# A change to a kernel

A Trainium2 kernel in raw Bass. Each change is traced through the code before it is run; then its result is given, and at the end why.

## The inputs

From the reference program:

~~~python
D_MODEL = 1024
BATCH = 1
SEQ = 256
DEPTH = 2
GROUP_WIDTH = D_MODEL // 2
D_MIX = 3 * GROUP_WIDTH
ATTN_HEADS = 4
ATTN_HEAD_DIM = GROUP_WIDTH // (2 * ATTN_HEADS)
Q_BLOCK = 128
SSD_HEAD_DIM = 64
SSD_HEADS = GROUP_WIDTH // SSD_HEAD_DIM
SSD_GROUPS = 2
SSD_STATE = 128
SSD_CONV = 4
SSD_CHUNK = 128
SSD_XBC = GROUP_WIDTH + 2 * SSD_GROUPS * SSD_STATE
SC_WIDTH = GROUP_WIDTH
SC_CONV = 3
D_FF = 2816
N_EXPERTS = 8
TOP_K = 2
D_FF_EXPERT = 3584
MOE_BLOCK = 256
EPS = 1e-6
QK_WIDTH = ATTN_HEADS * 2 * ATTN_HEAD_DIM
IN_WIDTHS = (QK_WIDTH, QK_WIDTH, ATTN_HEADS * 2 * ATTN_HEAD_DIM,
             GROUP_WIDTH, SSD_XBC, SSD_HEADS,
             SC_WIDTH, SC_WIDTH, SC_WIDTH)
IN_COLS = sum(IN_WIDTHS)
IN_SPLITS = tuple(int(v) for v in np.cumsum(IN_WIDTHS)[:-1])
kernel_name = 'hymba_style_diffattn_ssd_shortconv_moe'
~~~

The reference program's inputs, by name, type and shape:

~~~text
x: float32 [1, 256, 1024]
c: float32 [1, 1024]
w_mod: float32 [2, 1024, 6144]
b_mod: float32 [2, 6144]
norm_mix_pre: float32 [2, 1024]
norm_mix_post: float32 [2, 1024]
norm_ffn_pre: float32 [2, 1024]
norm_ffn_post: float32 [2, 1024]
w_in: float32 [2, 1024, 4616]
w_out: float32 [2, 1536, 1024]
lambda_qk: float32 [2, 4, 64]
attn_subln: float32 [2, 128]
ssd_conv_w: float32 [2, 4, 1024]
ssd_conv_b: float32 [2, 1024]
ssd_dt_bias: float32 [2, 8]
ssd_a_log: float32 [2, 8]
ssd_d: float32 [2, 8]
ssd_norm: float32 [2, 512]
sconv_w: float32 [2, 3, 512]
ffn_w1: float32 [1, 1024, 2816]
ffn_w3: float32 [1, 1024, 2816]
ffn_w2: float32 [1, 2816, 1024]
moe_router: float32 [1, 1024, 8]
moe_w1: float32 [1, 8, 1024, 3584]
moe_w3: float32 [1, 8, 1024, 3584]
moe_w2: float32 [1, 8, 3584, 1024]
~~~

## The kernel

This version passes the check below. Parts that the changes do not touch are left out, as marked.

~~~python
import math
from contextlib import ExitStack
import concourse.bass as bass
from concourse import mybir
ALU = mybir.AluOpType
ACT = mybir.ActivationFunctionType
AX = mybir.AxisListType
F32 = mybir.dt.float32
F32R = mybir.dt.float32r
I32 = mybir.dt.int32
U32 = mybir.dt.uint32
P = 128
EPS = 1e-6
NEG = -1e30
D = 1024
SEQ = 256
DEPTH = 2
GW = D // 2
HEADS = 4
HD = GW // (2 * HEADS)
SH, SP_, SG, SN = 8, 64, 2, 128
XBC = GW + 2 * SG * SN
SCONV, CCONV = 3, 4
FF = 2816
NE = 8
FE = 3584
KT = D // P
TT = SEQ // P
NM = 6 * KT
OFF = dict(q=0, k=GW, v=2 * GW, z=3 * GW, xbc=4 * GW, dt=4 * GW + XBC)
OFF["gb"] = OFF["dt"] + SH
OFF["gc"] = OFF["gb"] + GW
OFF["u"] = OFF["gc"] + GW
SLOT = 2048
RING = 6
STAGES = 3
JSTAGES = 6
LEAD = 3
FCH = 512
NCH = FE // FCH
JOB_SLOTS = NCH * 6
EXTRA = 4
COL_RANK = [NE - 1, 0, 0, 3, 4, 5, 6, 1, 2]
COL_BIG, COL_SMALL, COL_LOOP = 1, 3, 7
NCOL = len(COL_RANK) + EXTRA
SMALL = 64
NSMALL = 4
NOTHER = NE - 2 - NSMALL
LOOP_MIN, LOOP_MAX = 1 + NOTHER, 1 + NOTHER + EXTRA
G_SLOTS = (1 + NSMALL) * JOB_SLOTS
NQ = FF // 256
NMOD = NM // 2
FIRST_MOD = 2 * KT // 2
PE_MODS = (1, 3, 5)
OUTS = [("xbc", 0), ("xbc", 1), ("xbc", 2), ("xbc", 3), ("q", 0), ("k", 0), ("v", 0), ("v", 1),
        ("q", 1), ("k", 1), ("gc", 0), ("u", 0), ("gb", 0), ("gc", 1), ("u", 1), ("gb", 1),
        ("z", 0), ("z", 1)]
NOUT = len(OUTS)
TOKEN_MAJOR = ("v", "z")
WOUT_ORDER = [4, 5, 0, 1, 2, 3]
MIX_STEP = [1, 2, 3, 3, 4, 4]
NU = HEADS * TT
BESIDE = {
    0: [("dt", 0)], 2: [("cum", 0)], 5: [("tok", 0)],
    6: [("sc", 0)],
    7: [("pt", 0), ("sc", 1), ("decay", 0)],
    8: [("pv", 0), ("pt", 1), ("sc", 2)],
    9: [("pv", 1), ("pt", 2), ("sc", 3), ("ssd", 0)],
    10: [("pv", 2), ("pt", 3), ("sc", 4), ("decay", 1)],
    11: [("pv", 3), ("pt", 4), ("sc", 5)],
    12: [("pv", 4), ("pt", 5), ("sc", 6), ("ssd", 1)],
    13: [("pv", 5), ("pt", 6), ("sc", 7)],
    14: [("pv", 6), ("pt", 7)],
    15: [("pv", 7)],
    17: [("attT", 0)],
}
BEHIND = {
    0: [("dt_sp", 0), ("conv", 0)], 1: [("conv_out", 0), ("conv", 1)], 2: [("conv_out", 1), ("cum_sub", 0), ("conv", 2)],
    3: [("conv_out", 2), ("conv", 3)], 4: [("conv_out", 3), ("tile", 0)],
    5: [("tok_out", 0)],
    6: [("exp", 0), ("pd", 0), ("tile", 1)],
    7: [("pt_out", 0), ("exp", 1), ("dec_exp", 0), ("pd", 1), ("dec_cb", 0), ("tile", 2)],
    8: [("pt_out", 1), ("pv_out", 0), ("exp", 2), ("pd", 2), ("tile", 3)],
    9: [("pt_out", 2), ("pv_out", 1), ("exp", 3), ("pd", 3), ("y", 0), ("tile", 4)],
    10: [("pt_out", 3), ("pv_out", 2), ("exp", 4), ("dec_exp", 1), ("pd", 4), ("dec_cb", 1), ("tile", 5)],
    11: [("pt_out", 4), ("pv_out", 3), ("exp", 5), ("pd", 5), ("tile", 6)],
    12: [("pt_out", 5), ("pv_out", 4), ("exp", 6), ("pd", 6), ("y", 1), ("tile", 7)],
    13: [("pt_out", 6), ("pv_out", 5), ("exp", 7), ("pd", 7), ("sconv", 0)],
    14: [("pt_out", 7), ("pv_out", 6), ("sconv_split", 0)],
    15: [("pv_out", 7), ("att_ss", 0), ("sconv", 1)],
    16: [("attnorm", 0), ("sconv_split", 1)],
    17: [("zy", 0), ("attmix", 0), ("ssdnorm", 0)],
}
WITHIN = {0: [("ssdn", 0), ("tile", 8)], 1: [("tile", 9)], 2: [("ssdT", 0), ("tile", 10)], 3: [("tile", 11)]}
TILES = {"mix0": [(0, i) for i in range(8, 20)],
         "ffn": [(0, i) for i in range(20, 24)] + [(1, i) for i in range(15)],
         "mix1": [(1, i) for i in range(15, 24)]}
LATE = TILES["mix0"][8:]
SUM_AT = [6, 8, 9, 10, 11, 12, 13, 14, 16]
LATE_SUM_AT = [2, 3, 4, 4]
FINS = {(0, 0): (0, 8), (0, 1): (8, 16), (0, 2): (16, 20), (0, 3): (20, 24),
        (1, 0): (0, 15), (1, 1): (15, 24)}
def group():
    small = []
    for c in range(NSMALL * NCH):
        small += [("S", "w1", c, 0), ("S", "w1", c, 1), ("S", "w3", c, 0), ("S", "w3", c, 1)]
        if c:
            small += [("S", "w2", c - 1, 0), ("S", "w2", c - 1, 1)]
    small += [("S", "w2", NSMALL * NCH - 1, 0), ("S", "w2", NSMALL * NCH - 1, 1)]
    slots = []
    for ch in range(NCH):
        behind = [3, 1 if ch == 0 else 3, 6, 6, 3, 3] if ch < NCH - 1 else [6, 6, 6, 6, 2, 0]
        for (kind, half), n in zip([("w1", 0), ("w1", 1), ("w3", 0), ("w3", 1), ("w2", 0), ("w2", 1)], behind):
            slots.append(("B", kind, ch, half))
            slots += small[:n]
            del small[:n]
    assert not small and len(slots) == G_SLOTS
    return slots
GROUP = group()
AT = {slot: g for g, slot in enumerate(GROUP)}
LAST_C = NSMALL * NCH - 1
def steps_at(*steps):
    table = {}
    for g, step in steps:
        table.setdefault(min(g, G_SLOTS - 1), []).append(step)
    return table
def s_at(c):
    return max(AT["S", "w3", c, 1], AT["S", "w2", c - 1, 1] if c else 0)
def b_at(ch):
    return AT["B", "w3", ch, 1] + 3
def sum_at(j):
    return AT["S", "w2", NCH * j + NCH - 1, 1]
def lag(c):
    return 1 if c == LAST_C else 2
def half_order(ch):
    return (1, 0) if ch == NCH - 1 else (0, 1)
PLACES_C = 22
CS, BS = range(NSMALL * NCH), range(NCH)
GROUP_PE = steps_at(*[(s_at(c), ("sT", c)) for c in CS], *[(s_at(NCH * j - 1), ("rows", j)) for j in range(1, NSMALL)],
                    *[(b_at(ch), ("bT", ch)) for ch in BS], *[(sum_at(j) + 3, ("sum", j)) for j in range(NSMALL - 1)],
                    (s_at(PLACES_C), ("places", 0)), (sum_at(NSMALL - 1), ("next", 0)),
                    (G_SLOTS, ("sum", NSMALL - 1)))
GROUP_ACT = steps_at((2, ("y0", 0)),
                     *[(AT["S", "w1", c, 1] + 2, ("s1", c)) for c in CS], *[(AT["S", "w3", c, 1] + 2, ("s3", c)) for c in CS],
                     *[(s_at(c) + lag(c), ("silu", c)) for c in CS], *[(s_at(NCH * j - 1) + 2, ("rows", j)) for j in range(1, NSMALL)],
                     *[(s_at(c) + lag(c) + 1, ("hi", c)) for c in CS],
                     *[(AT["B", "w1", ch, 1] + 2, ("bsilu", ch)) for ch in BS], *[(b_at(ch) + 2, ("bhi", ch)) for ch in BS],
                     *[(sum_at(j) + 2, ("raw", j)) for j in range(NSMALL - 1)],
                     *[(sum_at(j) + 5, ("sum", j)) for j in range(NSMALL - 1)],
                     (G_SLOTS, ("next", 0)), (G_SLOTS, ("raw", NSMALL - 1)))
GROUP_DVE = steps_at(*[(s_at(c) + lag(c), ("act", c)) for c in CS], *[(s_at(NCH * j - 1) + 2, ("rows", j)) for j in range(1, NSMALL)],
                     *[(s_at(c) + lag(c) + 1, ("lo", c)) for c in CS],
                     *[(AT["B", "w3", ch, 1] + 2, ("bact", ch)) for ch in BS], *[(b_at(ch) + 2, ("blo", ch)) for ch in BS],
                     *[(AT["B", "w2", ch, 1] + 2, ("bsum", ch)) for ch in BS],
                     (14, ("gates", 0)), (50, ("back", 0)),
                     (s_at(PLACES_C - 2) + 2, ("select", 0)), (s_at(PLACES_C) + 2, ("places", 0)),
                     (G_SLOTS, ("next", 0)))
def by_pe(l, i):
    return l == 0 and i in PE_MODS
def schedule():
    s = []
    staged = [DEPTH * (NOUT + len(WOUT_ORDER)) + 3 * NQ]
    def split(l=0):
        if staged[0]:
            staged[0] -= 1
            s.append(("split", l, 0))
    def mods(l, a, b):
        for i in range(a, b):
            if by_pe(l, i):
                continue
            s.append(("mod", l, i))
            if by_pe(l, i + 1):
                s.append(("pemod", l, i + 1))
            s.append(("modcol", l, i))
    mods(0, 0, FIRST_MOD // 2)
    s.append(("xn", 0, 0))
    mods(0, FIRST_MOD // 2, FIRST_MOD)
    s.append(("params", 0, 0))
    split()
    s.append(("modfin", 0, 0))
    for l in range(DEPTH):
        if l:
            s.append(("xn", l, 0))
        s.append(("norm", l, 0))
        tiles = TILES["mix%d" % l]
        def steps(names):
            for name, j in names:
                s.append(("mod",) + tiles[j] if name == "tile" else (name, l, j))
        for i in range(NOUT):
            if i == 0:
                for _ in range(1 if l else LEAD - 1):
                    split()
            s.append(("out", l, i))
            steps(BESIDE.get(i, []))
            split(l)
            if l == 0 and i == 0:
                s.append(("lam", 0, 0))
            s.extend(("modcol",) + tiles[m] for m, at in enumerate(SUM_AT) if at == i and (l or m < 8))
            steps(BEHIND.get(i, []))
            if i == SUM_AT[8 if l else 7]:
                s.append(("modfin", l, 1))
            if l and i == 14:
                steps([("tile", 8)])
        for n in range(len(WOUT_ORDER)):
            if n == 5:
                s.append(("grow", l, 0))
                if l:
                    s.append(("grow", l, 1))
            s.append(("wout", l, n))
            if n < len(WOUT_ORDER) - 1:
                split(l)
            if l == 0:
                s.extend(("modcol",) + tiles[8 + m] for m, at in enumerate(LATE_SUM_AT) if at == n)
            steps(one for one in WITHIN.get(n, []) if one[0] != "tile" or l == 0)
        if l == 0:
            s.append(("modfin", l, 2))
        s.append(("post", l, 0))
        s.append(("xn", l, 1))
        s.append(("norm", l, 1))
        split(l)
        if l == 0:
            tiles = TILES["ffn"]
            made = summed = 0
            for q in range(NQ + 1):
                for step in (("up", q), ("gate", q), ("down", q - 1)):
                    if step[1] not in range(NQ):
                        continue
                    if step == ("down", NQ - 1):
                        s.append(("grow", l, 1))
                        s.append(("modfin", 1, 0))
                    s.append((step[0], l, step[1]))
                    if step != ("down", NQ - 1):
                        split(l)
                    done = 3 * q + ("up", "gate", "down").index(step[0])
                    if summed < made and done >= min(5 * summed // 3 + 3, 3 * NQ - 1):
                        s.append(("modcol",) + tiles[summed])
                        summed += 1
                        if tiles[summed - 1] == (0, NMOD - 1):
                            s.append(("modfin", 0, 3))
                    if made < len(tiles) and done >= 5 * made // 3:
                        s.append(("mod",) + tiles[made])
                        made += 1
            assert summed == len(tiles)
            s.append(("post", l, 1))
    return s
RMS = ["pre_mix", "ssd", "attn", "post_mix", "pre_ffn", "post_ffn"]
WIDE = ["pre_mix", "post_mix", "pre_ffn", "post_ffn"]
RMS_OF = dict(pre_mix=D, ssd=GW // SG, attn=2 * HD, post_mix=D, pre_ffn=D, post_ffn=D)
def lam_init(layer):
    return 0.8 - 0.6 * math.exp(-0.3 * layer)
def build(nc, x, c, w_mod, b_mod, norm_mix_pre, norm_mix_post, norm_ffn_pre, norm_ffn_post,
          w_in, w_out, lambda_qk, attn_subln, ssd_conv_w, ssd_conv_b, ssd_dt_bias,
          ssd_a_log, ssd_d, ssd_norm, sconv_w, ffn_w1, ffn_w3, ffn_w2,
          moe_router, moe_w1, moe_w3, moe_w2, out):
    def k_rows(w, k0, nk, col, n):
        return w.rearrange("(t p) n -> p t n", p=P)[:, k0:k0 + nk, col:col + n]
    def out_slot(l, i):
        kind, half = OUTS[i]
        if kind in TOKEN_MAJOR:
            return k_rows(w_in[l], half * 4, 4, OFF[kind], 512)
        return k_rows(w_in[l], 0, KT, OFF[kind] + 256 * half, 256)
    SCHED = schedule()
    of_step = {"out": out_slot,
               "wout": lambda l, n: k_rows(w_out[l], 2 * WOUT_ORDER[n], 2, 0, D),
               "up": lambda l, q: k_rows(ffn_w1[0], 0, KT, q * 256, 256),
               "gate": lambda l, q: k_rows(ffn_w3[0], 0, KT, q * 256, 256),
               "down": lambda l, q: k_rows(ffn_w2[0], 2 * q, 2, 0, D)}
    staged_src = [of_step[name](l, i) for name, l, i in SCHED if name in of_step]
    ND = len(staged_src)
    staged_at = {step: k for k, step in enumerate(one for one in SCHED if one[0] in of_step)}
    stream = []
    n_mod = n_pe = n_st = 0
    for name, l, i in SCHED:
        if name == "mod":
            stream.append(("mod", n_mod, k_rows(w_mod[l], 0, KT, i * 256, 256)))
            n_mod += 1
        elif name == "pemod":
            stream.append(("pemod", n_pe, k_rows(w_mod[l], 0, KT, i * 256, 256)))
            n_pe += 1
        elif name == "split":
            stream.append(("split", n_st, staged_src[n_st]))
            n_st += 1
    NS = len(stream)
    stream_of = [n for n, (kind, _, _) in enumerate(stream) if kind == "split"]
    stream_of_mod = [n for n, (kind, _, _) in enumerate(stream) if kind == "mod"]
    stream_of_pe = [n for n, (kind, _, _) in enumerate(stream) if kind == "pemod"]
    assert n_st == ND and all(kind == "split" for kind, _, _ in stream[-RING:])
    JOB = []
    for _ch in range(NCH + 1):
        if _ch < NCH:
            JOB += [("w1", _ch, 0), ("w1", _ch, 1), ("w3", _ch, 0), ("w3", _ch, 1)]
        if _ch:
            JOB += [("w2", _ch - 1, 0), ("w2", _ch - 1, 1)]
    assert len(JOB) == JOB_SLOTS and JOB_SLOTS % RING == 0 and JOB_SLOTS % JSTAGES == 0
    def slot_of(kind, ch):
        return JOB.index((kind, ch, 1))
    w1_v = moe_w1[0].rearrange("e (t p) n -> e p t n", p=P)
    w3_v = moe_w3[0].rearrange("e (t p) n -> e p t n", p=P)
    w2_v = moe_w2[0].rearrange("e (t p) n -> e p t n", p=P)
    def job_source(e, kind, ch, half):
        if kind == "w2":
            return w2_v[bass.ds(e, 1), :, ch * 4 + half * 2:ch * 4 + half * 2 + 2, :].rearrange("e p t n -> (e p) t n")
        v = w1_v if kind == "w1" else w3_v
        return v[bass.ds(e, 1), :, half * 4:half * 4 + 4, ch * FCH:(ch + 1) * FCH].rearrange("e p t n -> (e p) t n")
    with ExitStack() as ctx:
        def sb(name, shape, dt=F32, stack=ctx):
            return stack.enter_context(nc.sbuf_tensor(name, shape, dt))
        def sem(name):
            return ctx.enter_context(nc.semaphore(name))
# ... lines 310 to 367 left out
        PADX = CCONV - 1
        PADU = SCONV - 1
# ... lines 370 to 391 left out
        e_sb = m("e_sb", [P, 2, 2, SEQ])
        pd = m("pd", [P, 2, SEQ])
        ptT = m("ptT", [P, 2, SEQ])
        dtr, dta, dte_, dtu, dtl, dtz, dtv, dA, acum, nacum = (m(n, [P, TT, SH]) for n in (
# ... lines 396 to 451 left out
        h_rows = nc.dram_tensor("tokens", (SEQ, D), F32, kind="Internal").ap()
        y_rows = nc.dram_tensor("moe_rows", ((NCOL + 1) * P, D), F32, kind="Internal").ap()
        ps = ctx.enter_context(nc.psum_tensor("ps", [P, 8, 512], F32))
        def pair(b):
            return ps[:, b:b + 2, :].rearrange("p b n -> p (b n)")
        def mod_bank(l, i):
            if (l, i) in LATE:
                return 6
            return 3 if l and (l, i) in TILES["ffn"] else 2
        mod_order = [(l, i) for name, l, i in SCHED if name == "modcol"]
        assert mod_order == [(l, i) for name, l, i in SCHED if name == "mod"]
        FIN_AT = {fin: n + 1 for n, fin in enumerate((l, i) for name, l, i in SCHED if name == "modfin")}
        SSDB = 3
        DTC, ACC, ALC, CBC = 0, 16, 32, 256
        def norm_bank(l, s, g):
            return (0, 1, 4, 5)[g] if (l, s) == (1, 0) else 4 + g
        def grow_bank(l, i):
            return 4 if i == 0 else 6 if l else 0
        LGB, RB = 2, 3
        UPB, GATEB, TPB, YB = 0, 1, 2, 4
        XB, IDXB = [3, 6], 7
        SUP, SGATE = 6, 7
        def ahead(job):
            return 0 if isinstance(job, int) else job * JOB_SLOTS + G_SLOTS
        def ahead_landed(job):
            return 0 if isinstance(job, int) else job * (16 * JOB_SLOTS // RING) + 16 * G_SLOTS // RING
        PART = SLOT // 2
        def parts_of(i, job=0):
            here = 0 if isinstance(job, int) else job * (2 * JOB_SLOTS) + 2 * G_SLOTS
            return [here + (ND + 2 * i + part + 1) for part in range(2)]
        def columns(part):
            return slice(part * PART, (part + 1) * PART)
        GN, GD = NS + JOB_SLOTS, ND + JOB_SLOTS
# ... lines 485 to 535 left out
        vn_ready = sem("vn_ready")
        ssdT = sem("ssdT")
        sconv_ready = sem("sconv_ready")
        mixh_ready = sem("mixh_ready")
# ... lines 540 to 544 left out
        pt_done = sem("pt_done")
        pt_ready = sem("pt_ready")
        pv_done = sem("pv_done")
        pv_out = sem("pv_out")
        on_ready = sem("on_ready")
        attT = sem("attT")
# ... lines 551 to 598 left out
        def through(name, l, i):
            return staged_at[name, l, i] + 1
        def rq(l, name):
            return l * len(RMS) + RMS.index(name)
        def block_of(l, name, t):
            return TT * (len(WIDE) * l + WIDE.index(name)) + t + 1
        def col(tile, row):
            return pcol[:, tile * P + row:tile * P + row + 1]
        def cols(tile, row, n):
            return pcol[:, tile * P + row:tile * P + row + n]
        ROW_BMOD = 8
        GAIN = {"pre_mix": 0, "post_mix": 16, "pre_ffn": 32, "post_ffn": 48}
        ROW_CW = 64
        ROW_CB, ROW_SW, ROW_SN, ROW_AS = 0, 16, 40, 48
        DT_BIAS, A_LOG, D_SKIP = range(3)
        NOUT_Z = OUTS.index(("z", 1)) + 1
        NOUT_V = OUTS.index(("v", 1)) + 1
        NOUT_GB = OUTS.index(("gb", 1)) + 1
# ... lines 617 to 627 left out
            def load_expert(job, e):
                for i, (kind, ch, half) in enumerate(JOB):
                    s = (NS + i) % RING
                    sp.wait_ge(st_used, ahead(job) + (ND + i - RING + 1))
                    src = job_source(e, kind, ch, half)
                    sp.dma_start(ring[:, s, :].rearrange("p (a b) -> p a b", a=src.shape[1]),
                                 src).then_inc(landed[s], 16)
# ... lines 635 to 652 left out
        def _(pool):
# ... lines 654 to 674 left out
            def serve_rms(l, name, n):
                r = rq(l, name)
                pool.wait_ge(ss_ready, 2 * l + (1 if name == "attn" else 2))
                nc.gpsimd.tensor_scalar(msq[:, r, 0:n], sumsq[:, r, 0:n], 1.0 / RMS_OF[name], EPS, ALU.mult, ALU.add)
                nc.gpsimd.drain()
                nc.gpsimd.tensor_tensor(rstd[:, r, 0:n], msq[:, r, 0:n], neghalf[:, 0:n],
                                        ALU.pow).then_inc(rstd_ready, 1)
            def serve_blocks(l, name):
                r = rq(l, name)
                for t in range(TT):
                    pool.wait_ge(xs_ready, block_of(l, name, t))
                    nc.gpsimd.tensor_scalar(msq[:, r, t:t + 1], sumsq[:, r, t:t + 1], 1.0 / D, EPS, ALU.mult, ALU.add)
                    nc.gpsimd.drain()
                    nc.gpsimd.tensor_tensor(rstd[:, r, t:t + 1], msq[:, r, t:t + 1], neghalf[:, 0:1],
                                            ALU.pow).then_inc(xr_ready, 1)
            pool.wait_ge(c_ready, 1)
            for name, l, i in SCHED:
                if name == "xn":
                    serve_blocks(l, ("pre_mix", "pre_ffn")[i])
                elif name == "ssdn":
                    serve_rms(l, "ssd", TT * SG)
                elif name == "att_ss":
                    serve_rms(l, "attn", TT * HEADS)
# ... lines 698 to 706 left out
            def fetch():
                pool.indirect_dma_start(xg[:], None, h_rows[:, :], bass.IndirectOffsetOnAxis(ap=xidx[:, 0:1], axis=0)
                                        ).then_inc(xg_landed, 16)
# ... lines 710 to 747 left out
        def _(act):
# ... lines 749 to 751 left out
            loads = [(0, ROW_BMOD, b_mod.rearrange("l (t p) -> (l t) p", p=P)),
# ... lines 753 to 760 left out
                     (2, ROW_AS, attn_subln)]
            for tile, row, src in loads:
                act.dma_start(praw[row:row + src.shape[0], tile, :], src).then_inc(par_landed, 16)
            for i, v in enumerate((ssd_dt_bias, ssd_a_log, ssd_d)):
                act.dma_start(small[:, i, :], v.rearrange("l h -> (l h)").partition_broadcast(P)).then_inc(par_landed, 16)
# ... lines 766 to 773 left out
            def squares(l, name, parts, scratch):
                r = rq(l, name)
                for i, a in enumerate(parts):
                    if i and i % len(scratch) == 0:
                        nc.scalar.drain()
                    nc.scalar.activation(scratch[i % len(scratch)], a, ACT.Square, accum_out=sumsq[:, r, i:i + 1])
                nc.scalar.drain().then_inc(ss_ready, 1)
            def square_block(l, name, t, a):
                nc.scalar.activation(xn[:, t, :], a, ACT.Square, accum_out=sumsq[:, rq(l, name), t:t + 1])
                nc.scalar.drain().then_inc(xs_ready, 1)
# ... lines 784 to 799 left out
            for name, l, i in SCHED:
# ... lines 801 to 852 left out
                elif name == "ssdnorm":
                    act.wait_ge(v_ready, l + 1)
                    squares(l, "ssd", [ytok[:, t, g * 256:(g + 1) * 256] for t in range(TT) for g in range(SG)],
                            [cacc[:, j, :] for j in range(2)])
                elif name == "sconv_split":
                    act.wait_ge(sconv_ready, 2 * l + i + 1)
                    nc.scalar.copy(sc_hi[:, 2 * i:2 * i + 2, :], gbT[:, 2 * i:2 * i + 2, :]).then_inc(mixh_ready, 1)
                elif name == "exp":
                    n = P * (i % TT + 1)
                    act.wait_ge(sm_ready, NU * l + i + 1)
# ... lines 863 to 866 left out
                    nc.scalar.drain().then_inc(e_ready, 1)
                elif name == "pt_out":
                    n = P * (i % TT + 1)
                    act.wait_ge(pt_done, NU * l + i + 1)
                    nc.scalar.copy(ptT[:, i % 2, 0:n], ps[:, 7, 0:n]).then_inc(pt_ready, 1)
                elif name == "pv_out":
                    h, t = i // TT, i % TT
                    r = rq(l, "attn")
# ... lines 875 to 877 left out
                    nc.scalar.activation(cacc[:, 1, 0:P], o, ACT.Square, scale=er[:, i % 2, 0:1],
                                         accum_out=sumsq[:, r, t * HEADS + h:t * HEADS + h + 1])
                    nc.scalar.drain().then_inc(pv_out, 1)
                elif name == "att_ss":
                    nc.scalar.drain().then_inc(ss_ready, 1)
                elif name == "attmix":
                    act.wait_ge(attT, l + 1)
                    for t in range(TT):
                        nc.scalar.activation(att_hi[:, :, t * P:(t + 1) * P],
                                             ps[:, 6 + t, :].rearrange("p (h n) -> p h n", h=HEADS),
                                             ACT.Identity, scale=subc[:, l:l + 1]).then_inc(mixh_ready, 1)
                elif name == "ssdT":
                    act.wait_ge(ssdT, l + 1)
                    for j in range(4):
                        last = nc.scalar.activation(h_hi[:, 4 + j, :], pair(4)[:, j * SEQ:(j + 1) * SEQ], ACT.Identity,
# ... lines 893 to 917 left out
            def gathered_hi(job, banks=XB):
                for g in range(2):
                    act.wait_ge(xt_done, job * 2 + (g + 1))
                    nc.scalar.copy(xe_hi[:, 4 * g:4 * g + 4, :],
                                   ps[:, banks[g], :].rearrange("p (k n) -> p k n", k=4)).then_inc(xh_ready, 1)
            def gathered_small(n):
                act.wait_ge(gx_done, n)
                nc.scalar.copy(sx[:, :, 0:SMALL], ps[:, SGATE, :].rearrange("p (k n) -> p k n", k=KT)).then_inc(gx_hi, 1)
            def gathered_big(n, x_hi):
                for g in range(2):
                    act.wait_ge(gx_done, n + g)
                    nc.scalar.copy(x_hi[:, 4 * g:4 * g + 4, :],
                                   ps[:, XB[g], :].rearrange("p (k n) -> p k n", k=4)).then_inc(gx_hi, 1)
            def split_of(job, i):
                n = NS + i
                act.wait_ge(landed[n % RING], ahead_landed(job) + 16 * (n // RING + 1))
                act.wait_ge(st_used, ahead(job) + (ND + i - JSTAGES + 1))
                for part in map(columns, range(2)):
                    nc.scalar.copy(jst_hi[i % JSTAGES][:, part], ring[:, n % RING, part]).then_inc(hi_ready, 1)
# ... lines 937 to 950 left out
                def split(i):
                    split_of(job, i)
                def silu(ch):
                    act.wait_ge(st_used, ahead(job) + (ND + slot_of("w1", ch) + 1))
                    if ch:
                        act.wait_ge(m_ac, job * NCH + ch)
                    nc.scalar.activation(m_silu[:], ps[:, UPB, :], ACT.Silu).then_inc(m_sl, 1)
                def transposed(ch):
                    act.wait_ge(m_tp, job * NCH + (ch + 1))
                    nc.scalar.copy(a_hi[:, ch % 2], ps[:, TPB, :].rearrange("p (k n) -> p k n", k=4)).then_inc(m_th, 1)
# ... lines 961 to 1058 left out
        def _(dve):
            nc.vector.memset(praw[:], 0.0).then_inc(zeroed, 1)
            def per_head(a):
                return a.unsqueeze(2).to_broadcast([P, SH, SP_])
            def heads(a):
                return a.rearrange("p (h n) -> p h n", h=SH)
            def raw(a):
                return a.bitcast(F32)
# ... lines 1067 to 1082 left out
            def normalised(l, s):
                name = ("pre_mix", "pre_ffn")[s]
                r = rq(l, name)
                for t in range(TT):
                    dve.wait_ge(xr_ready, block_of(l, name, t))
                    nc.vector.tensor_scalar(xn[:, t, :], x_tok[:, t, :], rstd[:, r, t:t + 1], None, ALU.mult)
                    nc.vector.drain().then_inc(xn_ready, 1)
            def gated(t, part, gate):
                nc.vector.tensor_tensor(xn[:, t, :], part, gate[:], ALU.mult)
                nc.vector.drain()
            def added(l, name, t):
                dve.wait_ge(xr_ready, block_of(l, name, t))
                nc.vector.scalar_tensor_tensor(out=x_tok[:, t, :], in0=xn[:, t, :], scalar=rstd[:, rq(l, name), t:t + 1],
                                               in1=x_tok[:, t, :], op0=ALU.mult, op1=ALU.add)
                nc.vector.drain().then_inc(x_ready, 1)
            def post_norm(l, s):
                name = ("post_mix", "post_ffn")[s]
                dve.wait_ge(grow_ready, 2 * l + s + 1)
                for t in range(TT):
                    dve.wait_ge(xs_ready, block_of(l, name, t))
                    gated(t, pair(4 * s + 2 * t), gate_ffn if s else gate_row)
                    added(l, name, t)
            n_split = n_macc = 0
            dve.wait_ge(c_ready, 1)
            for name, l, i in SCHED:
# ... lines 1108 to 1252 left out
                elif name == "zy":
                    dve.wait_ge(proj_out, NOUT * l + NOUT_Z)
                    nc.vector.tensor_tensor(ytok, ytok, sz[:], ALU.mult)
                    nc.vector.drain().then_inc(v_ready, 1)
                elif name == "ssdn":
                    r = rq(l, "ssd")
                    dve.wait_ge(rstd_ready, 2 * l + 2)
                    for t in range(TT):
# ... lines 1261 to 1281 left out
                elif name == "sconv_split":
                    two = slice(2 * i, 2 * i + 2)
                    dve.wait_ge(mixh_ready, 6 * l + i + 1)
                    nc.vector.tensor_tensor(sc_lo[:, two, :], gbT[:, two, :], raw(sc_hi[:, two, :]),
                                            ALU.subtract).then_inc(mixl_ready, 1)
                elif name == "sc":
                    t = i % TT
                    n = P * (t + 1)
                    b = i % 2
                    dve.wait_ge(sc_done, NU * l + i + 1)
                    if NU * l + i >= 2:
                        dve.wait_ge(e_ready, NU * l + i - 1)
                    sc = ps[:, 6, :].rearrange("p (m n) -> p m n", m=2)[:, :, 0:n]
                    mk = maskq[:].rearrange("p a n -> p (a n)")[:, SEQ - n:SEQ].unsqueeze(1).to_broadcast([P, 2, n])
                    nc.vector.scalar_tensor_tensor(out=s_sb[:, b, :, 0:n], in0=sc, scalar=-HD ** -0.5, in1=mk,
                                                   op0=ALU.mult, op1=ALU.add)
                    nc.vector.drain()
                    nc.vector.tensor_reduce(nb[:, b], s_sb[:, b, :, 0:n], AX.X, ALU.min)
                    nc.vector.drain().then_inc(sm_ready, 1)
                elif name == "pd":
                    n = P * (i % TT + 1)
                    b = i % 2
                    dve.wait_ge(e_ready, NU * l + i + 1)
                    if NU * l + i >= 2:
                        dve.wait_ge(pt_done, NU * l + i - 1)
                        dve.wait_ge(pv_out, NU * l + i - 1)
                    nc.vector.reciprocal(er[:, b], es[:, b])
                    nc.vector.drain()
                    nc.vector.scalar_tensor_tensor(out=lr[:, b:b + 1], in0=es[:, b, 0:1], scalar=nlam[:, l:l + 1],
                                                   in1=er[:, b, 1:2], op0=ALU.mult, op1=ALU.mult)
                    nc.vector.drain()
                    nc.vector.scalar_tensor_tensor(out=pd[:, b, 0:n], in0=e_sb[:, b, 1, 0:n], scalar=lr[:, b:b + 1],
                                                   in1=e_sb[:, b, 0, 0:n], op0=ALU.mult, op1=ALU.add)
                    nc.vector.drain().then_inc(pd_ready, 1)
# ... lines 1316 to 1323 left out
                elif name == "attmix":
# ... lines 1325 to 1330 left out
                    last.then_inc(mixl_ready, 1)
                elif name == "ssdT":
                    for j in range(4):
                        if j % 2 == 0:
# ... lines 1335 to 1351 left out
            def split_of(job, i):
                n = NS + i
                for part, count in zip(map(columns, range(2)), parts_of(i, job)):
                    dve.wait_ge(hi_ready, count)
                    nc.vector.tensor_tensor(ring_lo[:, n % RING, part], ring[:, n % RING, part],
                                            raw(jst_hi[i % JSTAGES][:, part]), ALU.subtract).then_inc(lo_ready, 1)
            def select(table, column, places=posj):
                for t in range(TT):
                    one = lambda a: a[:, t, bass.ds(column, 1)]
                    nc.vector.tensor_scalar(sel[:, t, :], iota[:], one(places), one(table), ALU.is_equal, ALU.mult)
                nc.vector.drain().then_inc(sel_ready, 1)
            def select_group():
                dve.wait_ge(y_free, 1)
                for j, column in enumerate([COL_BIG + 1, COL_BIG] + [COL_SMALL + j for j in range(NSMALL)]):
                    n = P if j < G_SMALL else SMALL
                    for t in range(TT):
                        one = lambda a: a[:, t, column:column + 1]
                        nc.vector.tensor_scalar(gsel[:, j, t, 0:n], iota[:, 0:n], one(posj), one(mskj), ALU.is_equal, ALU.mult)
                nc.vector.drain().then_inc(gsel_ready, 1)
            def places(job):
                dve.wait_ge(pos_ready, job)
                nc.vector.tensor_copy(xidx[:], ps[:, IDXB, 0:1]).then_inc(xidx_ready, 1)
            def gathered_lo(job, banks=XB):
                for g in range(2):
                    dve.wait_ge(xh_ready, job * 2 + (g + 1))
                    nc.vector.tensor_tensor(xe_lo[:, 4 * g:4 * g + 4, :],
                                            ps[:, banks[g], :].rearrange("p (k n) -> p k n", k=4),
                                            raw(xe_hi[:, 4 * g:4 * g + 4, :]), ALU.subtract).then_inc(xl_ready, 1)
            def gathered_small(n):
                dve.wait_ge(gx_hi, n)
                nc.vector.tensor_tensor(sx[:, :, SMALL:], ps[:, SGATE, :].rearrange("p (k n) -> p k n", k=KT),
                                        raw(sx[:, :, 0:SMALL]), ALU.subtract).then_inc(gx_lo, 1)
            def gathered_big(n, x_hi, x_lo):
                for g in range(2):
                    dve.wait_ge(gx_hi, n + g)
                    nc.vector.tensor_tensor(x_lo[:, 4 * g:4 * g + 4, :],
                                            ps[:, XB[g], :].rearrange("p (k n) -> p k n", k=4),
                                            raw(x_hi[:, 4 * g:4 * g + 4, :]), ALU.subtract).then_inc(gx_lo, 1)
# ... lines 1390 to 1463 left out
            def by_column(table, by_expert):
                nc.vector.memset(table[:, :, NCOL:], 0.0)
                for t in range(TT):
                    nc.vector.tensor_tensor(pick[:, t], by_expert[:, t, :].unsqueeze(1).to_broadcast([P, NCOL, NE]),
                                            ohk[:], ALU.mult)
                nc.vector.drain()
                nc.vector.tensor_reduce(table[:, :, 0:NCOL], pick[:], AX.X, ALU.add)
                nc.vector.drain()
            def places_by_column():
                by_column(mskj, msk)
                by_column(posj, pose)
                nc.vector.tensor_tensor(posj[:, :, 0:NCOL], posj[:, :, 0:NCOL],
                                        shift[:].unsqueeze(1).to_broadcast([P, TT, NCOL]), ALU.subtract)
                nc.vector.drain()
# ... lines 1478 to 1528 left out
                def split(i):
                    split_of(job, i)
                def product(ch):
                    dve.wait_ge(m_sl, job * NCH + (ch + 1))
                    dve.wait_ge(st_used, ahead(job) + (ND + slot_of("w3", ch) + 1))
                    nc.vector.tensor_tensor(m_act[:, ch % 2, :], m_silu[:], ps[:, GATEB, :], ALU.mult).then_inc(m_ac, 1)
                def transposed(ch):
                    dve.wait_ge(m_th, job * NCH + (ch + 1))
                    nc.vector.tensor_tensor(a_lo[:, ch % 2], ps[:, TPB, :].rearrange("p (k n) -> p k n", k=4), raw(a_hi[:, ch % 2]),
                                            ALU.subtract).then_inc(m_tl, 1)
# ... lines 1539 to 1655 left out
        def _(pe):
            used = [0]
            def weights(l, name, i):
                k = used[0]
                used[0] += 1
                pe.wait_ge(lo_ready, k + 1)
                a = staged_src[k].shape[1]
                return [s.rearrange("p (a b) -> p a b", a=a)
                        for s in (st_hi[k % STAGES][:], ring_lo[:, stream_of[k] % RING, :])]
            mm = nc.tensor.matmul
            def product(dst, left, right, start, stop):
                (lh, ll), (rh, rl) = left, right
                mm(dst, lh, rh, start=start, stop=False)
                mm(dst, lh, rl, start=False, stop=False)
                return mm(dst, ll, rh, start=False, stop=stop)
            pe.wait_ge(consts, 1)
            pe.wait_ge(zeroed, 1)
            def mix_parts(tile, t):
                s = slice(t * P, (t + 1) * P)
                if tile < 4:
                    return att_hi[:, tile, s], att_lo[:, tile, s]
                if tile >= 8:
                    return sc_hi[:, tile - 8, s], sc_lo[:, tile - 8, s]
                return h_hi[:, tile, s], h_lo[:, tile, s]
            def blocks_last(by_block):
                pairs = [(t, k) for k in range(2) for t in range(TT)]
                return sorted(pairs) if by_block else pairs
            def keep_busy(bank, n):
                for _ in range(n):
                    mm(ps[:, bank, :], ident_r[:], mask_r[:].unsqueeze(1).to_broadcast([P, 4, P]), start=True, stop=True)
            n_mcol = n_pemod = 0
            for name, l, i in SCHED:
# ... lines 1688 to 1786 left out
                elif name == "decay":
# ... lines 1788 to 1801 left out
                    last.then_inc(row_done, 1)
                elif name == "ssd":
                    pe.wait_ge(mt_ready, 2 * l + i + 1)
                    for h in range(SH):
# ... lines 1806 to 1813 left out
                    last.then_inc(y_done, 1)
                elif name == "ssdT":
                    pe.wait_ge(vn_ready, l + 1)
                    for j in range(4):
                        for t in range(TT):
                            last = nc.tensor.transpose(pair(4)[:, j * SEQ + t * P:j * SEQ + (t + 1) * P],
                                                       ytok[:, t, j * P:(j + 1) * P], ident[:])
                    last.then_inc(ssdT, 1)
                elif name == "sc":
                    h, t = i // TT, i % TT
                    n = P * (t + 1)
# ... lines 1825 to 1834 left out
                    last.then_inc(sc_done, 1)
                elif name == "pt":
                    pe.wait_ge(pd_ready, NU * l + i + 1)
                    for k in range(i % TT + 1):
                        last = nc.tensor.transpose(ps[:, 7, k * P:(k + 1) * P], pd[:, i % 2, k * P:(k + 1) * P], ident[:])
                    last.then_inc(pt_done, 1)
                elif name == "pv":
                    h, t = i // TT, i % TT
                    pe.wait_ge(pt_ready, NU * l + i + 1)
                    if i == 0:
                        pe.wait_ge(proj_out, NOUT * l + NOUT_V)
                    if NU * l + i >= 1:
                        pe.wait_ge(pv_out, NU * l + i)
                    for k in range(t + 1):
                        last = mm(ps[:, 7, 256:384], ptT[:, i % 2, k * P:(k + 1) * P], v_tok[:, k, h * P:(h + 1) * P],
# ... lines 1850 to 1931 left out
            def places(job):
                pe.wait_ge(sel_ready, job + 1)
                for t in range(TT):
                    last = mm(ps[:, IDXB, 0:1], sel[:, t, :], tok_id[:, t:t + 1], start=(t == 0), stop=(t == TT - 1))
                last.then_inc(pos_ready, 1)
            def gather_small(j):
                for kt in range(KT):
                    for t in range(TT):
                        last = mm(ps[:, SGATE, kt * SMALL:(kt + 1) * SMALL], h_tok[:, t, kt * P:(kt + 1) * P],
                                  gsel[:, G_SMALL + j, t, 0:SMALL], start=(t == 0), stop=(t == TT - 1))
                last.then_inc(gx_done, 1)
            def gather_big(j):
                for g in range(2):
                    for k in range(4):
                        kt = 4 * g + k
                        for t in range(TT):
                            last = mm(ps[:, XB[g], k * P:(k + 1) * P], h_tok[:, t, kt * P:(kt + 1) * P], gsel[:, j, t, :],
                                      start=(t == 0), stop=(t == TT - 1))
                    last.then_inc(gx_done, 1)
            def gather(job, banks=XB):
                pe.wait_ge(xg_landed, job * 16)
                for g in range(2):
                    for k in range(4):
                        kt = 4 * g + k
                        last = nc.tensor.transpose(ps[:, banks[g], k * P:(k + 1) * P], xg[:, kt * P:(kt + 1) * P], ident[:])
                    last.then_inc(xt_done, 1)
# ... lines 1958 to 1966 left out
            def both(bank, left, rh, rl, start, stop):
                if not stop:
                    mm(ps[:, bank, :], left, rh, start=start, stop=False)
                last = mm(ps[0:SMALL, bank, :], left[:, 0:SMALL], rl, start=False, stop=False)
                return mm(ps[:, bank, :], left, rh, start=False, stop=True) if stop else last
            def expert(job, first=False):
                slot = [0]
                def job_weights(kind):
                    i = slot[0]
                    assert JOB[i][0] == kind
                    slot[0] += 1
                    a = 2 if kind == "w2" else 4
                    return [s.rearrange("p (a b) -> p a b", a=a)
                            for s in (jst_hi[i % JSTAGES][:], ring_lo[:, (NS + i) % RING, :])], parts_of(i, job)
                def transpose(ch):
                    pe.wait_ge(m_ac, job * NCH + (ch + 1))
                    for k in range(4):
                        last = nc.tensor.transpose(ps[:, TPB, k * P:(k + 1) * P], m_act[:, ch % 2, k * P:(k + 1) * P], ident[:])
                    last.then_inc(m_tp, 1)
# ... lines 1986 to 2134 left out
_INS = ["x", "c", "w_mod", "b_mod", "norm_mix_pre", "norm_mix_post", "norm_ffn_pre", "norm_ffn_post",
# ... lines 2136 to 2138 left out
_OUTS = [((1, SEQ, D), "float32")]
def kernel(**inputs):
# ... lines 2141 to 2146 left out
    for name in _INS:
        a = _np.ascontiguousarray(inputs[name])
        arrays[f"in_{name}_dram"] = a
        args.append(nc.dram_tensor(f"in_{name}_dram", a.shape, _mybir.dt.from_np(a.dtype), kind="ExternalInput").ap())
    for i, (shape, dtype) in enumerate(_OUTS):
        dt = _mybir.dt.from_np(_np.dtype(dtype))
        args.append(nc.dram_tensor(f"out_{i}_dram", shape, dt, kind="ExternalOutput").ap())
# ... lines 2154 to 2157 left out
~~~

## The check

Each version is built for the chip and then run in the instruction-level simulator with its race detector on. The run must end, and the outputs must be finite and agree with the reference within bounds. A version can fail by a data race, a semaphore race, a deadlock, NaN or inf, wrong values, a read of memory that it has not written, or a refusal by the build. The simulator fills memory that was never written with NaN and refuses most reads of bytes that still belong to an earlier tile.

## Change 1, to the kernel above

~~~diff
--- before.py
+++ after.py
@@ -68,8 +68,8 @@
     9: [("pv", 1), ("pt", 2), ("sc", 3), ("ssd", 0)],
     10: [("pv", 2), ("pt", 3), ("sc", 4), ("decay", 1)],
     11: [("pv", 3), ("pt", 4), ("sc", 5)],
-    12: [("pv", 4), ("pt", 5), ("sc", 6), ("ssd", 1)],
-    13: [("pv", 5), ("pt", 6), ("sc", 7)],
+    12: [("pv", 4), ("ssd", 1), ("sc", 6), ("pt", 5)],
+    13: [("sc", 7), ("pv", 5), ("pt", 6)],
     14: [("pv", 6), ("pt", 7)],
     15: [("pv", 7)],
     17: [("attT", 0)],
@@ -84,20 +84,20 @@
     9: [("pt_out", 2), ("pv_out", 1), ("exp", 3), ("pd", 3), ("y", 0), ("tile", 4)],
     10: [("pt_out", 3), ("pv_out", 2), ("exp", 4), ("dec_exp", 1), ("pd", 4), ("dec_cb", 1), ("tile", 5)],
     11: [("pt_out", 4), ("pv_out", 3), ("exp", 5), ("pd", 5), ("tile", 6)],
-    12: [("pt_out", 5), ("pv_out", 4), ("exp", 6), ("pd", 6), ("y", 1), ("tile", 7)],
+    12: [("pv_out", 4), ("y", 1), ("exp", 6), ("pt_out", 5), ("pd", 6), ("tile", 7)],
     13: [("pt_out", 6), ("pv_out", 5), ("exp", 7), ("pd", 7), ("sconv", 0)],
     14: [("pt_out", 7), ("pv_out", 6), ("sconv_split", 0)],
     15: [("pv_out", 7), ("att_ss", 0), ("sconv", 1)],
     16: [("attnorm", 0), ("sconv_split", 1)],
     17: [("zy", 0), ("attmix", 0), ("ssdnorm", 0)],
 }
-WITHIN = {0: [("ssdn", 0), ("tile", 8)], 1: [("tile", 9)], 2: [("ssdT", 0), ("tile", 10)], 3: [("tile", 11)]}
+WITHIN = {0: [("ssdn", 0), ("tile", 8)], 2: [("ssdT", 0), ("tile", 9)], 3: [("tile", 10)], 4: [("tile", 11)]}
 TILES = {"mix0": [(0, i) for i in range(8, 20)],
          "ffn": [(0, i) for i in range(20, 24)] + [(1, i) for i in range(15)],
          "mix1": [(1, i) for i in range(15, 24)]}
 LATE = TILES["mix0"][8:]
 SUM_AT = [6, 8, 9, 10, 11, 12, 13, 14, 16]
-LATE_SUM_AT = [2, 3, 4, 4]
+LATE_SUM_AT = [3, 4, 5, 5]
 FINS = {(0, 0): (0, 8), (0, 1): (8, 16), (0, 2): (16, 20), (0, 3): (20, 24),
         (1, 0): (0, 15), (1, 1): (15, 24)}
 def group():
~~~

### Trace

1. Hunks in order.
 - `BESIDE[12]`: PE order changes from pv4, pt5, sc6, ssd1 to pv4, ssd1, sc6, pt5. Touches bank 7 (pt, pv), bank 6 (sc), `pd`, `ptT`, `pt_done`, `sc_done`, `y_done`.
 - `BESIDE[13]`: sc7 now comes before pv5 and pt6. Banks 6 and 7.
 - `BEHIND[12]`: pv_out4, y1, exp6, pt_out5, pd6. ACT now runs pv_out4 before exp6 and pt_out5; the y1 entry comes before pd6.
 - `WITHIN`: late tiles 9, 10, 11 move from n = 1, 2, 3 to n = 2, 3, 4.
 - `LATE_SUM_AT`: [2,3,4,4] becomes [3,4,5,5]. Bank 6 by `mod_bank`.

2. Does the new order at 12 make a cycle? PE pv4 waits `pt_ready` 5, set by pt_out4 at 11. ssd1 waits `mt_ready` 2, whose work (dec_cb 1) is listed at 10. DVE sc6 waits `sc_done` 7, and PE issues sc6 before pt5. ACT exp6 waits `sm_ready` 7, from DVE sc6. PE pt5 waits `pd_ready` 6, from pd5 at 11. ACT pt_out5 then waits `pt_done` 6. DVE pd6 waits `e_ready` 7, `pt_done` 5 and `pv_out` 5, all from earlier entries. At 13, pv5 waits `pt_ready` 6 and `pv_out` 5, both from 12. The printed waits contain no cycle.

3. Is `ptT` safe? pt_out5 writes `ptT[:, 1]`, last read by pv3. pt5 is issued after pv3 and pv4 on PE, and matmuls complete in program order, so `pt_done` 6 covers pv3. Closed by `act.wait_ge(pt_done, NU * l + i + 1)`.

4. Bank 7 holds pt output at columns 0:256 and pv output at 256:384. Who keeps ACT's readers off it while PE writes? Old order at 12: PE pv4, pt5; ACT pt_out5, pv_out4. pt_out5 waits `pt_done` 6, so the following pv_out4 could only read once pt5 had finished writing. Then pv5 waits `pv_out` 5 before PE writes the bank again. That alternation was the complete guard.

5. New order: ACT runs pv_out4 first. The lines naming its input `o` are partly left out, but pv's result lies in `ps[:, 7, 256:384]`, and `pv_out` is the semaphore pv waits for before overwriting it. So pv_out reads bank 7. On PE, after pv4 come ssd1, sc6 and pt5. Does pt5 wait for pv_out4? Its printed body has only `pe.wait_ge(pd_ready, NU * l + i + 1)`, that is 6 in layer 0.

6. Could `pd_ready` 6 imply it? pd5 waits `e_ready` 6, then `pt_done` 4 and `pv_out` 4. The value 4 means pv_out0 to pv_out3, not pv_out4. exp5, which gives `e_ready` 6, precedes pv_out4 on ACT, so it gives no later bound either. ssd1's printed wait is `mt_ready`. The middle of PE's sc is left out, but a wait that frees bank 6 would concern DVE sc5, whose printed waits reach only `sc_done` 6 and `e_ready` 4. Nothing printed orders pt5's writes after pv_out4's read.

7. Are disjoint columns enough? No: the Trainium skill's PSUM page says to guard by bank and quadrant, and that a TensorE write with a ScalarE read of one bank raises a collision even at disjoint columns. pt5 is `i % TT + 1 = 2` transposes over all partitions of bank 7, and pv_out4 reads the same partitions. ssd1 and sc6 lie between pv4 and pt5 and give time, but time is not an order. Layer 1 repeats it with `NU * l` added.

8. At 13, ACT keeps pt_out6, pv_out5. PE has sc7, pv5, pt6, so pt6 is finished before pv_out5 reads. This place closes through pt_out6's wait.

9. Is bank 6 still guarded? Formerly pt(i-1) stood before sc(i): its `pd_ready` i implies exp(i-1), hence `sm_ready` i, hence DVE's read of sc(i-1). Now sc6 precedes pt5, and sc7 precedes pt6, so that implied order is gone. Whether PE sc carries its own wait is in left-out lines, so this remains open; if it does not, the result is another race with DVE's read of bank 6.

10. Late tiles: the sequence stays t8, t9, sum, t10, sum, t11, sum, sum, merely one n later. `("modfin", 0, 2)` is appended after the n loop, so its four sums still precede it. grow(0,0) needs gate tiles 8 to 11, covered by `FINS[(0, 1)] = (8, 16)`. `mod_order` keeps its assertion. The stream is generated from the same table, and its tail remains splits. No fault is evident here.

11. Weighing: no cycle is visible, and the tile shift looks sound. The strongest finding is pt5 writing bank 7 with no order against pv_out4's read, since pt_out5 no longer precedes pv_out4. The possible bank 6 race is of the same kind. The forecast is a data race by PSUM bank conflict; the doubt is whether ssd1's or sc6's left-out lines hold an ordering wait.

Verdict before the run: it fails with a data race (chance of passing: 14 in 100).

### Result

The version failed with a data race.

~~~text
PsumBankConflict: PSUM bank conflict (core 0): Activation READ(ps) and the earlier PE WRITE(ps) both use PSUM bank 7, partitions 0-31, and nothing orders them: the earlier instruction is PE instruction #778 and engine Activation is only synchronized with PE instructions through #764.
Prior Instruction I-9264 :  PE Matmult out=[dt.float32@ps_set+3712:[[4096, 128], [1, 128]]] in=[dt.float32@ident_set:[[128, 128], [1, 128]], dt.float32@pd_set+384:[[512, 128], [1, 128]]] start_tensor_calc=True stop_tensor_calc=True is_transpose=True tile_size=(128, 128) tile_position=(0, 0)  update:S[pt_done]++1
Current Instruction I-2087 : ACT Activation wait:S[pv_done]>=5 out=[dt.float32@xn_set+768:[[2048, 128], [1, 128]]] in=[dt.float32@ps_set+3840:[[4096, 128], [1, 128]], 0, dt.float32@er_set:[[4, 128], [1, 1]], 0] func=ActivationFunctionType.Identity 
~~~

## Trying a fix

Steps 4 to 7 found this: the current instruction, waiting `pv_done` 5, is `pv_out` 4 reading bank 7 (3840); prior PE #778 is `pt` 5's second transpose (3712). ACT knows PE only through #764. `pt_out` 5 must precede `pv_out` 4; elsewhere that order stands.

~~~diff
--- before.py
+++ after.py
@@ -85,5 +85,5 @@
     10: [("pt_out", 3), ("pv_out", 2), ("exp", 4), ("dec_exp", 1), ("pd", 4), ("dec_cb", 1), ("tile", 5)],
     11: [("pt_out", 4), ("pv_out", 3), ("exp", 5), ("pd", 5), ("tile", 6)],
-    12: [("pv_out", 4), ("y", 1), ("exp", 6), ("pt_out", 5), ("pd", 6), ("tile", 7)],
+    12: [("y", 1), ("exp", 6), ("pt_out", 5), ("pv_out", 4), ("pd", 6), ("tile", 7)],
     13: [("pt_out", 6), ("pv_out", 5), ("exp", 7), ("pd", 7), ("sconv", 0)],
     14: [("pt_out", 7), ("pv_out", 6), ("sconv_split", 0)],
~~~

`pt_out` 5 waits `pt_done` 6, so `pv_out` 4 reads after `pt` 5 in both layers, and `pv` 5 still waits `pv_out` 5. `exp` 6 needs only `sc` 6, issued before `pt` 5, so no cycle appears. Bank 6 is the remaining risk: `sc` 6 ran before #778 without a report, so its left-out lines likely hold a wait. The later tile moves have not been exercised yet. Chance of passing: 83 in 100.

The patched version passed the check.

The run confirms that with `("pt_out", 5)` back before `("pv_out", 4)` the check passes, though it was not run on a chip. The patch cures the fault and gives up only the early `pv_out` 4. By the printed lines, a wait for `pv_out` to reach `NU * l + i` in `pt` for `i == 5` would also do; it was not run. "`exp` 6 needs only `sc` 6" rests partly on left-out lines: its printed wait is `act.wait_ge(sm_ready, NU * l + i + 1)`. The bank 6 "likely" was a guess.

## Why change 1 failed

The deciding rule is in the Trainium skill's PSUM page: guard by bank and quadrant, disjoint columns notwithstanding. Before the change, the wait of `pt_out` 5 also protected the `pv_out` 4 queued behind it on ACT. On a chip an overlap in time raises `PSUM_COLLISION` and colliding reads mostly get wrong data, so this is a real hazard.

The trace in hindsight. The forecast was right, by the true cause; steps 4 to 7 decided it. The message settles the doubt of step 11: the left-out lines of ssd1 and sc6 gave no order for this pair. One small slip, step 10: "merely one n later" covers t8 as well, but tile 8 stays at n = 0; tiles 9 to 11 and the four sums move. Step 9's bank 6 doubt rested on left-out lines. The patched version keeps the tile shift, and sc6 before pt5 and sc7 before pt6, and passes, so the simulator accepts all of these; which left-out line orders bank 6 is not shown.

To carry over. When reordering the writes or evacuations of two results that share a PSUM bank and a 32-partition quadrant, check for each reader that the other result's write is ordered against it.
